# A change to a kernel

A Trainium2 kernel in Tile for eight cores. Each change is traced through the code before it is run; then its result is given, and at the end why.

## The inputs

From the reference program:

~~~python
D_MODEL = 1024
BATCH = 1
SEQ = 256
DEPTH = 2
HEAD_DIM = 64
Q_BLOCK = 128
MLA_HEADS = 4
MLA_Q_RANK = 256
MLA_KV_RANK = 128
MLA_NOPE = 64
MLA_ROPE = 32
MLA_QK = MLA_NOPE + MLA_ROPE
MLA_V = 64
ROPE_THETA = 10000.0
SWA_Q_HEADS = 8
SWA_KV_HEADS = 2
SWA_WINDOW = 128
SB_HEADS = 4
WIDTH_A = MLA_HEADS * MLA_V
WIDTH_B = SWA_Q_HEADS * HEAD_DIM
WIDTH_C = SB_HEADS * HEAD_DIM
MIX_WIDTH = WIDTH_A + WIDTH_B + WIDTH_C
COLS_A = MLA_Q_RANK + MLA_KV_RANK + MLA_ROPE
COLS_B = (SWA_Q_HEADS + 2 * SWA_KV_HEADS) * HEAD_DIM
COLS_C = 3 * SB_HEADS * HEAD_DIM
IN_COLS = COLS_A + COLS_B + COLS_C
D_FF = 2816
N_EXPERTS = 8
TOP_K = 2
D_FF_EXPERT = 3584
MOE_BLOCK = 256
N_DENSE = (DEPTH + 1) // 2
N_MOE = DEPTH // 2
RMS_EPS = 1e-6
NEG = -1e30
kernel_name = "hybrid_mla_swa_stickbreaking_moe"
_drawn_inputs = setup_float32
def setup_float32(seed: int = 0) -> dict:
    keys = jax.random.split(jax.random.key(0), 22)
    def nrm(i, shape, scale):
        return jax.random.normal(keys[i], shape, jnp.float32) * scale
    def gain(i, shape):
        return 1.0 + nrm(i, shape, 0.02)
    L = DEPTH
    return {
        "x": nrm(0, (BATCH, SEQ, D_MODEL), 1.0),
        "attn_norm_g": gain(1, (L, D_MODEL)),
        "w_in": nrm(2, (L, D_MODEL, IN_COLS), D_MODEL ** -0.5),
        "mla_cq_norm_g": gain(3, (L, MLA_Q_RANK)),
        "mla_w_uq": nrm(4, (L, MLA_Q_RANK, MLA_HEADS * MLA_QK), MLA_Q_RANK ** -0.5),
        "mla_ckv_norm_g": gain(5, (L, MLA_KV_RANK)),
        "mla_w_ukv": nrm(6, (L, MLA_KV_RANK, MLA_HEADS * (MLA_NOPE + MLA_V)), MLA_KV_RANK ** -0.5),
        "mla_qn_g": gain(7, (L, MLA_QK)),
        "mla_kn_g": gain(8, (L, MLA_QK)),
        "swa_qn_g": gain(9, (L, HEAD_DIM)),
        "swa_kn_g": gain(10, (L, HEAD_DIM)),
        "swa_sinks": nrm(11, (L, SWA_Q_HEADS), 1.0),
        "out_norm_g": gain(12, (L, MIX_WIDTH)),
        "w_out": nrm(13, (L, MIX_WIDTH, D_MODEL), MIX_WIDTH ** -0.5),
        "ffn_norm_g": gain(14, (L, D_MODEL)),
        "dense_w_gate": nrm(15, (N_DENSE, D_MODEL, D_FF), D_MODEL ** -0.5),
        "dense_w_up": nrm(16, (N_DENSE, D_MODEL, D_FF), D_MODEL ** -0.5),
        "dense_w_down": nrm(17, (N_DENSE, D_FF, D_MODEL), D_FF ** -0.5),
        "router_w": nrm(18, (N_MOE, D_MODEL, N_EXPERTS), D_MODEL ** -0.5),
        "moe_w_gate": nrm(19, (N_MOE, N_EXPERTS, D_MODEL, D_FF_EXPERT), D_MODEL ** -0.5),
        "moe_w_up": nrm(20, (N_MOE, N_EXPERTS, D_MODEL, D_FF_EXPERT), D_MODEL ** -0.5),
        "moe_w_down": nrm(21, (N_MOE, N_EXPERTS, D_FF_EXPERT, D_MODEL), D_FF_EXPERT ** -0.5),
    }
def setup_float32(seed=0):
    import zlib
    import numpy as np
    out = dict(_drawn_inputs(seed))
    spreads = {}
    factors = {'mla_cq_norm_g': 5.825,
     'mla_ckv_norm_g': 3.363,
     'mla_qn_g': 6.924,
     'mla_kn_g': 4.023,
     'swa_qn_g': 3.949,
     'swa_kn_g': 2.982,
     'ffn_norm_g': 2.784}
    for name, (base, spread) in spreads.items():
        noise = np.random.default_rng([zlib.crc32(name.encode()), seed]).standard_normal(out[name].shape)
        drawn = base * np.exp(spread * noise) if base else spread * noise
        out[name] = __import__('jax').numpy.asarray(drawn.astype(out[name].dtype))
    for name, factor in factors.items():
        out[name] = (out[name] * factor).astype(out[name].dtype)
    return out
def setup_inputs():
    return {k: jnp.asarray(v).astype(jnp.bfloat16) for k, v in setup_float32(0).items()}
~~~

## The kernel

This version passes the check below. Parts that the changes do not touch are left out, as marked.

~~~python
import numpy as np
from contextlib import ExitStack
from concourse import mybir
import concourse.bass as bass
F32 = mybir.dt.float32
F16 = mybir.dt.float16
BF = mybir.dt.bfloat16
AF = mybir.ActivationFunctionType
OP = mybir.AluOpType
AX = mybir.AxisListType
GROUP = [list(range(8))]
EPS = 1e-6
CAP = 128
NEG = -float(2 ** 99)
def input_shard_spec():
    e = ("core_a", "core_b", "hbm")
    return {
        "moe_w_gate": (None, e, None, None),
        "moe_w_up": (None, e, None, None),
        "moe_w_down": (None, e, None, None),
        "dense_w_gate": (None, None, e),
        "dense_w_up": (None, None, e),
        "dense_w_down": (None, e, None),
        "w_out": (None, None, e),
    }
def _tables():
    p = np.arange(128)
    t = {}
    C = {}
# ... lines 30 to 33 left out
    for r in range(8):
# ... lines 35 to 57 left out
        for n, a in parts.items():
            C[n] = (off, off + a.shape[1])
            off += a.shape[1]
        arrs.append(np.concatenate([np.ascontiguousarray(b16).view(np.float32)] + [a.astype(np.float32) for a in parts.values()], 1))
    glob = np.zeros((128, 256 + 128 + 128 + 256), np.float16)
    glob[:, 0:128] = np.eye(128)
# ... lines 64 to 68 left out
    glob[:, 512:768] = np.arange(1, 257)[None, :]
    return np.stack(arrs), C, off, glob
def kernel(tc, ins, outs):
    nc = tc.nc
    V, A, G, PE, SP = nc.vector, nc.scalar, nc.gpsimd, nc.tensor, nc.sync
# ... lines 74 to 81 left out
    with tc.sbuf_pool(name="per", bufs=1) as per:
        s_ps = ExitStack()
        psum = s_ps.enter_context(tc.psum_pool(name="psum", bufs=8))
        def table(name):
            tc.keep_in_program_order(A.preload_act_table_set(name))
        table("natural_log_exp_and_others")
        def ps(dt=F32, name="ps"):
            return psum.tile([128, 2048 // (4 if dt == F32 else 2)], dt, tag="ps", name=name)
        GU = [per.tile([128, 8, 512], BF, name=f"gu{i}", tag=f"gu{i}") for i in range(14)]
        s_w1, s_l0, s_l1 = ExitStack(), ExitStack(), ExitStack()
        W1p = s_w1.enter_context(tc.sbuf_pool(name="W1p", bufs=1, side="right"))
        tab = W1p.tile([128, TW], F32, name="tab")
        glb = per.tile([128, 768], F16, name="glb")
        oh8 = per.tile([128, 8], F32, name="oh8")
        id32 = per.tile([128, 128], F32, name="id32")
        id16 = glb[:, 0:128]
        x_own = per.tile([128, 2, 128], F32, name="x_own")
        epsc = per.tile([128, 1], F32, name="epsc")
        V.memset(epsc[:], EPS)
        def c(n, lo=0, hi=None):
            a, z = C[n]
            if n in ("cmask", "smask", "nmask", "swab"):
                return tab[:, 0:576].bitcast(BF)[:, a + lo:(a + hi if hi is not None else z)]
            return tab[:, a + lo:(a + hi if hi is not None else z)]
        prev = []
        def pre(out, in_, depth=4):
            d = SP.dma_start(out=out, in_=in_)
            if len(prev) >= depth:
                tc.add_manual_dep(d.ins, prev[-depth].name, mybir.DependencyInfo(mybir.DependencyClass.Sync, mybir.DependencyReason.DATA), reason="few loads in flight")
            prev.append(d.ins)
        def load_w1(pool, l):
            w1 = pool.tile([128, 8, 800], BF, name=f"w1_{l}", tag=f"BIG{l}")
            wi = ins["w_in"]
            def ld(dst0, n, src):
                f = pre if l else (lambda o, i: SP.dma_start(out=o, in_=i))
                f(w1[:, :, dst0:dst0 + n], wi[l, :, src].rearrange("(k p) c -> p k c", p=128))
# ... lines 118 to 125 left out
        def load_small(eng):
            S = {}
            gl = per.tile([128, 2, 3], BF, name="gl")
            gb = per.tile([128, 2, 320], BF, name="gb")
            snk = per.tile([128, 2], BF, name="snk")
# ... lines 131 to 133 left out
            glf = per.tile([128, 2, 3], F32, name="glf")
# ... lines 135 to 138 left out
            snf = per.tile([128, 2], F32, name="snf")
            G.tensor_scalar(out=snf[:], in0=snk[:], scalar1=-1.0, scalar2=None, op0=OP.mult)
            return glf, gb, snf
        def load_late(eng):
            go = per.tile([128, 2, 8], BF, name="go")
            og = ins["out_norm_g"]
            for l in range(2):
                eng.dma_start(out=go[0:64, l, :], in_=og[l, 256:768].rearrange("(r p) -> p r", p=64))
                eng.dma_start(out=go[64:128, l, 0:4], in_=og[l, 0:256].rearrange("(r p) -> p r", p=64))
                eng.dma_start(out=go[64:128, l, 4:8], in_=og[l, 768:1024].rearrange("(r p) -> p r", p=64))
            gf = per.tile([128, 3, 128], BF, name="gf")
            eng.dma_start(out=gf[:, 0:2, :], in_=ins["ffn_norm_g"][:, bass.ds(pid * 128, 128)].unsqueeze(0).to_broadcast([128, 2, 128]))
            eng.dma_start(out=gf[:, 2, :], in_=ins["attn_norm_g"][1:2, bass.ds(pid * 128, 128)].to_broadcast([128, 128]))
            return go, gf
        def load_uw(pool, l):
            uq = pool.tile([128, 2, 96], BF, name=f"uq_{l}")
            pre(uq[:], ins["mla_w_uq"][l, :, bass.ds(h_ * 96, 96)].rearrange("(k p) c -> p k c", p=128))
            ukv = pool.tile([128, 128], BF, name=f"ukv_{l}")
            pre(ukv[:], ins["mla_w_ukv"][l, :, bass.ds(h_ * 128, 128)])
            return uq, ukv
        def load_wo(pool, l, go, tag):
            wo = pool.tile([128, 8, 128], BF, name=f"wo_{l}", tag=tag)
            pre(wo[0:64, :, :], ins["w_out"][l, 256:768, :].rearrange("(r p) c -> p r c", p=64))
            pre(wo[64:128, 0:4, :], ins["w_out"][l, 0:256, :].rearrange("(r p) c -> p r c", p=64))
            pre(wo[64:128, 4:8, :], ins["w_out"][l, 768:1024, :].rearrange("(r p) c -> p r c", p=64))
            return wo
        def rstd(out, in_, n):
            A.activation(out, in_, AF.Ln, bias=epsc[0:out.shape[0], :], scale=1.0 / n)
            A.activation(out, out, AF.Exp, scale=-0.5)
        def allgather(out, mine, stream=None):
            with tc.collective(replica_groups=GROUP, shared_outs=[out], sems=1) as cc:
                (r,) = cc.sems
                inc = cc.remote_dma_broadcast_einops(out, mine, remote_sem=r, repeat="R p f -> S p R f")
                cc.wait_inc(r, inc, acquire=[out])
        def alltoall(out, mine):
            with tc.collective(replica_groups=GROUP, shared_outs=[out], sems=1) as cc:
                (r,) = cc.sems
                inc = cc.remote_dma_broadcast_einops(out, mine, remote_sem=r, rearrange="R P S F -> S P R F")
                cc.wait_inc(r, inc, acquire=[out])
        def bcast_row(pool, r2, name):
            p = ps(name="psR")
            for blk in range(2):
                PE.matmul(p[:, blk * 128:(blk + 1) * 128], lhsT=r2[:, blk:blk + 1].to_broadcast([128, 128]), rhs=id32[:], start=True, stop=True)
            o = pool.tile([128, 256], F32, name=name, tag="Rb")
            V.tensor_copy(o[:], p[:, 0:256])
            return o
        def ttr(out, in0, in1, op0, op1, accum, scale=1.0, init=0.0):
            V.tensor_tensor_reduce(out=out, in0=in0, in1=in1, scale=scale, scalar=init, op0=op0, op1=op1, accum_out=accum)
        def attention(pool, W, l, H, ss):
            def T(shape, dt, name, tag=None):
                return pool.tile(shape, dt, name=f"{name}_{l}", tag=f"{tag or name}_{l}")
# ... lines 190 to 193 left out
            QD = F32 if l == 0 else F16
# ... lines 195 to 205 left out
            def proj(out, hh, col, n, q, hi_only=False):
                for k in range(8):
                    for i in range(1 if hi_only else nh):
                        PE.matmul(out, lhsT=w1[:, k, col:col + n], rhs=hh[i][:, k, q], start=(k == 0 and i == 0), stop=(k == 7 and (hi_only or i == nh - 1)))
# ... lines 210 to 239 left out
            def tokmajor(blk):
                p = ps(name="psB")
                for k in range(8):
                    for i, h in enumerate(H):
                        n = 288 if i == 0 else 160
                        PE.matmul(p[:, 0:n], lhsT=h[:, k, blk * 128:(blk + 1) * 128], rhs=w1[:, k, 384:384 + n], start=(k == 0 and i == 0), stop=(k == 7 and i == nh - 1))
                psB.append(p)
            tokmajor(0)
            psD = ps(name="psD")
            for t in range(2):
                PE.matmul(psD[:, 0:1], lhsT=sqA[:, t * 128:(t + 1) * 128], rhs=glb[:, 385:386], start=(t == 0), stop=(t == 1))
            for blk in range(2):
                PE.matmul(psD[:, 1 + blk:2 + blk], lhsT=sqA[:, 256 + blk * 128:384 + blk * 128], rhs=glb[:, 256:257], start=True, stop=True)
            psQ = ps(name="psQ")
            CQ = [cqh, cql][:nh]
            CK = [ckh, ckl][:nh]
            for t in range(2):
                for i, q in enumerate(CQ):
                    PE.matmul(psQ[:, 0:96], lhsT=q[:, t, :], rhs=uq[:, t, :], start=(t == 0 and i == 0), stop=(t == 1 and i == nh - 1))
            for blk in range(2):
                for i, q in enumerate(CK):
                    PE.matmul(psQ[:, 128 + blk * 128:256 + blk * 128], lhsT=q[:, blk * 128:(blk + 1) * 128], rhs=ukv[:], start=(i == 0), stop=(i == nh - 1))
            psZ = ps(name="psZ")
            PE.matmul(psZ[:, 0:256], lhsT=kT[:, 256:384], rhs=kT[:, 0:256], start=True, stop=True)
            tokmajor(1)
            w3 = T([128, 3], F32, "w3")
            V.scalar_tensor_tensor(out=w3[:], in0=psD[:, 0:3], scalar=1.0 / 128, in1=re[:, 1, :], op0=OP.mult, op1=OP.add)
            lw = T([128, 3], F32, "lw")
            f3 = T([128, 3], F32, "f3")
            g3 = T([128, 3], F32, "g3")
            A.activation(lw[:], w3[:], AF.Ln)
            A.activation(f3[:], lw[:], AF.Exp, scale=-0.5)
            A.activation(g3[:], lw[:], AF.Exp, scale=0.5)
            az = T([128, 256], F32, "az")
            zs = T([128, 256], F32, "zs")
            A.activation(az[:], psZ[:, 0:256], AF.Abs, scale=rq8[:])
            A.activation(az[:], az[:], AF.Exp, scale=-1.0)
            A.activation(az[:], az[:], AF.Ln, bias=1.0)
            junk = T([128, 128], F32, "junk")
            S3 = T([128, 3], F32, "S3")
            A.activation(junk[:, 0:96], psQ[:, 0:96], AF.Square, accum_out=S3[:, 0:1])
            for blk in range(2):
                kn = psQ[:, 128 + blk * 128:192 + blk * 128]
                A.activation(junk[:, 0:64], kn, AF.Square, accum_out=S3[:, 1 + blk:2 + blk])
            sp2 = T([128, 2], F32, "sp2")
            n4 = T([128, 2, 2], F32, "n4")
            def sums(blk):
                pe = psB[blk][:, 0:32]
                A.activation(junk[:, 0:32], pe, AF.Square, accum_out=sp2[:, blk:blk + 1])
            sums(0)
            sums(1)
            V.tensor_tensor(out=sp2[:], in0=sp2[:], in1=w3[:, 1:3], op=OP.mult)
            rg = T([128, 2], F32, "rg")
            rr = T([128, 2], F32, "rr")
            V.tensor_tensor(out=rr[:], in0=r2, in1=r2, op=OP.mult)
            V.tensor_tensor(out=sp2[:], in0=sp2[:], in1=rr[:], op=OP.mult)
            V.tensor_tensor(out=S3[:, 1:3], in0=S3[:, 1:3], in1=sp2[:], op=OP.add)
            V.scalar_tensor_tensor(out=S3[:], in0=w3[:], scalar=96 * EPS, in1=S3[:], op0=OP.mult, op1=OP.add)
            A.activation(S3[:], S3[:], AF.Ln, scale=1.0 / 96)
            A.activation(S3[:], S3[:], AF.Exp, scale=-0.5)
            V.tensor_tensor(out=rg[:], in0=g3[:, 1:3], in1=r2, op=OP.mult)
            V.scalar_tensor_tensor(out=zs[:], in0=psZ[:, 0:256], scalar=rq8[:], in1=c("nmask"), op0=OP.mult, op1=OP.add)
            V.scalar_tensor_tensor(out=az[:], in0=zs[:], scalar=0.0, in1=az[:], op0=OP.max, op1=OP.add)
            G.tensor_tensor(out=zs[:], in0=zs[:], in1=az[:], op=OP.subtract)
            qr = T([128, 3, 96], QD, "qr")
            V.tensor_tensor(out=rg[:], in0=rg[:], in1=S3[:, 1:3], op=OP.mult)
            for blk in range(2):
                V.scalar_tensor_tensor(out=qr[:, 1 + blk, 64:96], in0=psB[blk][:, 0:32], scalar=rg[:, blk:blk + 1], in1=gb[:, l, 160:192], op0=OP.mult, op1=OP.mult)
            V.scalar_tensor_tensor(out=qr[:, 0, :], in0=psQ[:, 0:96], scalar=S3[:, 0:1], in1=gb[:, l, 0:96], op0=OP.mult, op1=OP.mult)
            rt = T([128, 3, 64], F32, "rt")
            cs = c("cs").rearrange("p (a b) -> p a b", a=3)
# ... lines 311 to 313 left out
            for blk in range(2):
                V.scalar_tensor_tensor(out=qr[:, 1 + blk, 0:64], in0=psQ[:, 128 + blk * 128:192 + blk * 128], scalar=S3[:, 1 + blk:2 + blk], in1=gb[:, l, 96:160], op0=OP.mult, op1=OP.mult)
            V.tensor_tensor(out=qr[:, :, 64:96], in0=rt[:, :, 0:32], in1=rt[:, :, 32:64], op=OP.add)
            pT = ps(QD, name="pT")
            for i in range(3):
                PE.transpose(pT[0:96, i * 128:(i + 1) * 128], qr[:, i, :], idq)
            for blk in range(2):
                for j in range(2):
                    cc_ = psB[blk][:, 32 + j * 64:96 + j * 64]
                    A.activation(junk[:, 64:128], cc_, AF.Square, accum_out=n4[:, blk, j:j + 1])
            V.scalar_tensor_tensor(out=n4[:], in0=n4[:], scalar=1.0 / 64, in1=re[:, 1, 1:3].unsqueeze(2).to_broadcast([128, 2, 2]), op0=OP.mult, op1=OP.add)
            A.activation(n4[:], n4[:], AF.Ln)
            A.activation(n4[:], n4[:], AF.Exp, scale=-0.5)
            qT = T([96, 384], QD, "qT")
            A.activation(qT[:], pT[0:96, 0:384], AF.Copy)
            spm = T([128, 256], F32, "spm")
            V.tensor_tensor(out=spm[:], in0=az[:], in1=c("smask"), op=OP.mult)
            cum = T([128, 256], F32, "cum", "sqA")
            V.tensor_tensor_scan(out=cum[:], data0=glb[:, 256:257].to_broadcast([128, 256]), data1=spm[:], initial=0.0, op0=OP.mult, op1=OP.add)
            nT = T([128, 1], F32, "nT")
            V.tensor_scalar(out=nT[:], in0=cum[:, 255:256], scalar1=-1.0, scalar2=None, op0=OP.mult)
            V.tensor_tensor(out=zs[:], in0=zs[:], in1=cum[:], op=OP.add)
            eZ = T([128, 256], F16, "eZ")
            A.activation(eZ[:], zs[:], AF.Exp, bias=nT[:])
            psS = ps(name="psS")
            PE.matmul(psS[:, 0:256], lhsT=qT[:, 0:128], rhs=qT[:, 128:384], start=True, stop=True)
            wq = T([128, 4, 64], QD, "wq")
            for blk in range(2):
                for j in range(2):
                    V.scalar_tensor_tensor(out=wq[:, blk * 2 + j, :], in0=psB[blk][:, 32 + j * 64:96 + j * 64], scalar=n4[:, blk, j:j + 1], in1=gb[:, l, 192 + j * 64:256 + j * 64], op0=OP.mult, op1=OP.mult)
            pT2 = ps(QD, name="pT2")
            for i in range(4):
                PE.transpose(pT2[0:64, i * 128:(i + 1) * 128], wq[:, i, :], idq)
            wT = T([64, 4, 128], QD, "wT")
            A.activation(wT[:], pT2[0:64, 0:512].rearrange("p (a b) -> p a b", a=4), AF.Copy)
            vs = T([128, 2, 128], F16, "vs")
            va = T([128, 2, 64], F16, "va")
            for blk in range(2):
                A.activation(vs[:, blk, :], psB[blk][:, 160:288], AF.Copy, scale=r2[:, blk:blk + 1])
                A.activation(va[:, blk, :], psQ[:, 192 + blk * 128:256 + blk * 128], AF.Copy, scale=f3[:, 1 + blk:2 + blk])
            sc = 96.0 ** -0.5
            sA = T([128, 256], F32, "sA", "spm")
            mA = T([128, 1], F32, "mA")
            lA = T([128, 1], F32, "lA")
            eA = T([128, 256], F16, "eA")
            ttr(sA[:], psS[:, 0:256], c("cmask"), OP.add, OP.min, mA[:], scale=-sc, init=3e38)
            A.activation(eA[:], sA[:], AF.Exp, bias=mA[:], scale=-1.0, accum_out=lA[:])
            V.reciprocal(out=lA[:], in_=lA[:])
            dA = T([128, 3, 128], F16, "dA")
            V.tensor_scalar(out=dA[:, 0, :], in0=id16, scalar1=lA[:], scalar2=None, op0=OP.mult)
            psW = ps(name="psW")
            PE.matmul(psW[:, 0:128], lhsT=wT[:, 0, :], rhs=wT[:, 1, :], start=True, stop=True)
            PE.matmul(psW[:, 128:384], lhsT=wT[:, 2, :], rhs=wT[:, 1::2, :], start=True, stop=True)
            sW = T([128, 384], F32, "sW", "wT")
            eW = T([128, 384], F16, "eW")
            mW = T([128, 2], F32, "mW")
            lW = T([128, 2], F32, "lW")
            kW = T([128, 2], F32, "kW")
            for j, sl in enumerate((slice(0, 128), slice(128, 384))):
                ttr(sW[:, sl], psW[:, sl], c("swab")[:, sl], OP.add, OP.min, mW[:, j:j + 1], scale=-0.125, init=nsnk)
                A.activation(eW[:, sl], sW[:, sl], AF.Exp, bias=mW[:, j:j + 1], scale=-1.0, accum_out=lW[:, j:j + 1])
            V.tensor_scalar(out=kW[:], in0=mW[:], scalar1=nsnk, scalar2=None, op0=OP.subtract)
            A.activation(kW[:], kW[:], AF.Exp)
            V.tensor_tensor(out=lW[:], in0=lW[:], in1=kW[:], op=OP.add)
            V.reciprocal(out=lW[:], in_=lW[:])
            for j in range(2):
                V.tensor_scalar(out=dA[:, 1 + j, :], in0=id16, scalar1=lW[:, j:j + 1], scalar2=None, op0=OP.mult)
            sT = T([128, 7, 128], F16, "sT")
            psOm = ps(name="psOm")
            psOw = ps(name="psOw")
            ptZ = ps(F16, name="ptZ")
            for i in range(2):
                PE.transpose(ptZ[:, i * 128:(i + 1) * 128], eZ[:, i * 128:(i + 1) * 128], id16)
            V.tensor_copy(sT[:, 2:4, :], ptZ[:, 0:256].rearrange("p (a b) -> p a b", a=2))
            for i in range(2):
                PE.matmul(psOm[64:128, 128:256], lhsT=vs[:, i, 64:128], rhs=sT[:, 2 + i, :], start=(i == 0), stop=(i == 1))
            ptA = ps(name="ptA")
            for i in range(2):
                PE.matmul(ptA[:, i * 128:(i + 1) * 128], lhsT=eA[:, i * 128:(i + 1) * 128], rhs=dA[:, 0, :], start=True, stop=True)
# ... lines 393 to 419 left out
            ev32 = pool.tile([128, 8, 132], F32, name=f"evo_{l}", tag=f"T1_{l}")
# ... lines 421 to 438 left out
        def share_h(pool, g, tag, add=None):
            hm = pool.tile([128, 2, 128], F16, name=f"hm_{tag}", tag="hm")
            pay = pool.tile([128, 130], F32, name=f"payh_{tag}", tag="payh")
            sst = pool.tile([128, 2], F32, name=f"sst_{tag}")
            pt = ps(F16, name="pth")
            for blk in range(2):
                if add is not None:
                    V.tensor_tensor(out=x_own[:, blk, :], in0=x_own[:, blk, :], in1=add[:, blk * 128:(blk + 1) * 128], op=OP.add)
                V.tensor_tensor(out=hm[:, blk, :], in0=x_own[:, blk, :], in1=g, op=OP.mult)
                A.activation(ps(name="junkx")[:, 0:128], x_own[:, blk, :], AF.Square, accum_out=sst[:, blk:blk + 1])
                PE.transpose(pt[:, blk * 128:(blk + 1) * 128], hm[:, blk, :], id16)
            V.tensor_copy(pay[:].bitcast(F16)[:, 0:256], pt[:, 0:256])
            V.tensor_copy(pay[:, 128:130], sst[:])
            ev32 = per.tile([128, 8, 130], F32, name=f"evh_{tag}", tag="T2")
            ev = ev32[:].bitcast(F16)
            allgather(ev32[:], pay[:])
            ss = pool.tile([128, 2], F32, name=f"ssh_{tag}")
            V.tensor_reduce(out=ss[:], in_=ev32[:, :, 128:130].rearrange("p r j -> p j r"), axis=AX.X, op=OP.add)
            return ev, ss
        def reduce_cols(pool, pay3, tag):
            ev3 = pool.tile([128, 8, 256], F16, name=f"ev3_{tag}", tag="T3")
            alltoall(ev3[:], pay3[:])
            px = ps(name="px")
            for R in range(8):
                PE.matmul(px[:, 0:256], lhsT=id16, rhs=ev3[:, R, :], start=(R == 0), stop=(R == 7))
            return px
        L0 = s_l0.enter_context(tc.sbuf_pool(name="L0", bufs=1, side="right"))
        xt = L0.tile([128, 2, 1024], BF, name="xt", tag="T1_0")
        xin = ins["x"][0].rearrange("(t p) d -> p t d", p=128)
        g0 = L0.tile([128, 8], BF, name="g0")
        for blk in range(2):
            SP.dma_start(out=xt[:, blk, :], in_=xin[:, blk, :])
        A.dma_start(out=glb[:], in_=glob_d[:])
        A.dma_start(out=g0[:], in_=ins["attn_norm_g"][0, :].rearrange("(k p) -> p k", p=128))
        w1_0 = load_w1(L0, 0)
        A.dma_start(out=id32[:], in_=eye_d[:])
        glf, gb, snf = load_small(G)
        uq, ukv = load_uw(L0, 0)
        pre(tab[:], tab_d[bass.ds(pid, 1), :, :].rearrange("o p f -> p (o f)"))
        xo = L0.tile([128, 2, 128], BF, name="xo")
        go, gf = load_late(G)
# ... lines 480 to 482 left out
        dg = L0.tile([128, 8, 704], BF, name="dg")
# ... lines 484 to 486 left out
        dd = L0.tile([128, 3, 1024], BF, name="dd")
# ... lines 488 to 490 left out
        rw = per.tile([128, 8, 8], BF, name="rw")
        A.dma_start(out=rw[:], in_=ins["router_w"][0].rearrange("(k p) e -> p k e", p=128))
        def load_gu(i):
            w = ins["moe_w_gate" if i % 2 == 0 else "moe_w_up"]
            for k in range(0, 8, 2):
                pre(GU[i][:, k:k + 2, :], w[0, 0, k * 128:(k + 2) * 128, (i // 2) * 512:(i // 2 + 1) * 512].rearrange("(k p) c -> p k c", p=128))
        wdin = ins["moe_w_down"][0, 0].rearrange("(f p) d -> p f d", p=128)
        D = {}
        def load_d(pool, name, hf, f0, n, tag=None):
            t = pool.tile([128, n, 512], BF, name=name, tag=tag or name)
            for f in range(0, n, 2):
                pre(t[:, f:f + 2, :], wdin[:, f0 + f:f0 + f + 2, hf * 512:(hf + 1) * 512])
            for f in range(n):
                D[hf, f0 + f] = t[:, f, :]
# ... lines 505 to 512 left out
        g0f = L0.tile([128, 8], F32, name="g0f")
        V.tensor_copy(g0f[:], g0[:])
        V.tensor_copy(x_own[:], xo[:])
        ss0 = L0.tile([128, 2], F32, name="ss0")
        idb = per.tile([128, 128], BF, name="idb")
        V.tensor_copy(idb[:], id16)
        hh = per.tile([128, 8, 256], F16, name="hh", tag="T2")
        hl = L0.tile([128, 8, 256], F16, name="hl", tag="T3")
# ... lines 521 to 530 left out
        junk0 = L0.tile([128, 1024], BF, name="junk0", tag="wT_0")
        for blk in range(2):
            A.activation(junk0[:], xt[:, blk, :], AF.Square, accum_out=ss0[:, blk:blk + 1])
        attention(L0, W0, 0, [hh, hl], ss0[:])
        ev, ss = share_h(L0, gf[:, 0, :], "f0")
# ... lines 536 to 539 left out
        act = L0.tile([128, 3, 256], F16, name="act", tag="wT_0")
        for f, fs in enumerate(sizes):
            pg, pu = ps(name="pg"), ps(name="pu")
# ... lines 543 to 545 left out
            t = L0.tile([128, 256], F32, name=f"ffg{f}", tag=("zs_0", "az_0", "spm_0")[f])
# ... lines 547 to 550 left out
        pay3 = L0.tile([128, 8, 256], F16, name="pay3", tag="BIG0")
        for blk in range(2):
            for hf in range(2):
                py = ps(name="py")
# ... lines 555 to 558 left out
                if hf == 0:
                    V.tensor_scalar(out=dst, in0=src, scalar1=ss[:, blk:blk + 1], scalar2=None, op0=OP.mult)
                else:
                    A.activation(dst, src, AF.Copy, scale=ss[:, blk:blk + 1])
        px = reduce_cols(L0, pay3, "f0")
        ev1, ss1 = share_h(per, gf[:, 2, :], "a1", add=px)
        s_l0.close()
        L1a = tc.sbuf_pool(name="L1a", bufs=1)
# ... lines 567 to 571 left out
        attention(A1, W1, 1, [ev1[:, :, 0:256]], ss1[:])
        V.tensor_copy(oh8[:], c("oh"))
        s_a1.close()
        s_w1.close()
        M = s_l1.enter_context(tc.sbuf_pool(name="M", bufs=1))
        load_d(M, "D1b", 1, 8, 8)
        hm = M.tile([128, 2, 128], F16, name="hm_m")
        ev, ss = share_h(per, gf[:, 1, :], "m")
        rm = M.tile([128, 2], F32, name="rm")
        rstd(rm[:], ss[:], 1024)
        s_ps.close()
        psum = s_ps.enter_context(tc.psum_pool(name="psm", bufs=1))
        def pm(tag, dt=F32, name="pm"):
            return psum.tile([128, 2048 // (4 if dt == F32 else 2)], dt, tag=tag, name=name)
        pgu = [pm(f"g{i}", name=f"pgu{i}") for i in range(3)]
        for t in pgu:
            V.memset(t[:], 0.0)
        pl = pm("m", name="pl")
        for blk in range(2):
            for k in range(8):
                PE.matmul(pl[:, blk * 8:blk * 8 + 8], lhsT=ev[:, k, blk * 128:(blk + 1) * 128], rhs=rw[:, k, :], start=(k == 0), stop=(k == 7))
        def small(name, shape=(2, 8), dt=F32):
            return M.tile([128] + list(shape), dt, name=name)
        lg, top, msk, gte = small("lg"), small("top"), small("msk"), small("gte")
        nm1, den = small("nm1", (2,)), small("den", (2,))
        m16 = small("m16", dt=F16)
        for blk in range(2):
            V.tensor_scalar(out=lg[:, blk, :], in0=pl[:, blk * 8:blk * 8 + 8], scalar1=rm[:, blk:blk + 1], scalar2=None, op0=OP.mult)
            V.max(out=top[:, blk, :], in_=lg[:, blk, :])
            V.tensor_scalar(out=m16[:, blk, :], in0=lg[:, blk, :], scalar1=top[:, blk, 1:2], scalar2=None, op0=OP.is_ge)
        U = glb[:, 128:256]
        ones = glb[:, 256:384]
        pp = pm("y3", name="pp")
        for blk in range(2):
            PE.matmul(pp[:, 16:24], lhsT=ones, rhs=m16[:, blk, :], start=(blk == 0), stop=(blk == 1))
        PE.matmul(pp[:, 0:8], lhsT=U, rhs=m16[:, 0, :], start=True, stop=True)
        PE.matmul(pp[:, 8:16], lhsT=ones, rhs=m16[:, 0, :], start=True, stop=False)
        PE.matmul(pp[:, 8:16], lhsT=U, rhs=m16[:, 1, :], start=False, stop=True)
        pos = small("pos", (3, 8))
        V.tensor_copy(pos[:, 2, :], pp[:, 16:24])
        V.scalar_tensor_tensor(out=pos[:, 0:2, :], in0=pp[:, 0:16].rearrange("p (a e) -> p a e", a=2), scalar=1.0, in1=m16[:], op0=OP.add, op1=OP.mult)
        own3 = small("own3", (3, 8))
        ow = small("ow", (3,))
        V.tensor_tensor(out=own3[:], in0=pos[:], in1=oh8[:].unsqueeze(1).to_broadcast([128, 3, 8]), op=OP.mult)
        V.tensor_reduce(out=ow[:], in_=own3[:], axis=AX.X, op=OP.add)
        iota = glb[:, 512:768]
        P = small("P", (2, 256), BF)
        for blk in range(2):
            V.tensor_scalar(out=P[:, blk, :], in0=iota, scalar1=ow[:, blk:blk + 1], scalar2=None, op0=OP.is_equal)
        cnt = small("cnt", (2,), mybir.dt.int32)
        mx = small("mx", (1,))
        G.tensor_scalar(out=cnt[:, 0:1], in0=ow[:, 2:3], scalar1=1.0, scalar2=None, op0=OP.max)
        V.tensor_reduce(out=mx[:], in_=pos[:, 2, :], axis=AX.X, op=OP.max)
        V.tensor_scalar(out=mx[:], in0=mx[:], scalar1=128.5, scalar2=127.0, op0=OP.is_ge, op1=OP.mult)
        V.tensor_scalar(out=cnt[:, 1:2], in0=mx[:], scalar1=1.0, scalar2=None, op0=OP.add)
        cv = nc.values_load(cnt[0:1, 0:1], engines=[mybir.EngineType.PE], min_val=1, max_val=256)
        cv2 = nc.values_load(cnt[0:1, 1:2], engines=[mybir.EngineType.PE], min_val=1, max_val=128)
        sreg, sreg2 = PE.shape_register(0), PE.shape_register(1)
        PE.move_shape([sreg], [[(1, cv)]])
        PE.move_shape([sreg2], [[(1, cv2)]])
        def dyn(ap, reg=sreg):
            return ap.shape_from_register(reg)
        hn = M.tile([128, 2, 1024], BF, name="hn")
        for blk in range(2):
            pt = pm(f"y{blk}", F16, name="ptm")
            for k in range(8):
                PE.transpose(pt[:, k * 128:(k + 1) * 128], ev[:, k, blk * 128:(blk + 1) * 128], id16)
            for hf in range(2):
                A.activation(hn[:, blk, hf * 512:(hf + 1) * 512], pt[:, hf * 512:(hf + 1) * 512], AF.Copy, scale=rm[:, blk:blk + 1])
        hs = M.tile([128, 8, 256], BF, name="hs")
        for k in range(0, 8, 2):
            pg = pm(("y2", "m", "y0", "y1")[k // 2], name="pgat")
            V.memset(pg[:], 0.0)
            for kk in range(2):
                for blk in range(2):
                    PE.matmul(dyn(pg[:, kk * 256:(kk + 1) * 256]), lhsT=hn[:, blk, (k + kk) * 128:(k + kk + 1) * 128], rhs=dyn(P[:, blk, :]), start=(blk == 0), stop=(blk == 1))
            dst = hs[:, k:k + 2, :].rearrange("p a b -> p (a b)")
            if k % 4 == 0:
                V.tensor_copy(dst, pg[:])
            else:
                A.activation(dst, pg[:], AF.Copy)
        V.tensor_scalar(out=nm1[:], in0=top[:, :, 0], scalar1=-1.0, scalar2=None, op0=OP.mult)
        V.tensor_tensor(out=den[:], in0=top[:, :, 1], in1=nm1[:], op=OP.add)
        A.activation(den[:], den[:], AF.Exp)
        for blk in range(2):
            A.activation(gte[:, blk, :], lg[:, blk, :], AF.Exp, bias=nm1[:, blk:blk + 1])
        table("silu_and_others")
        V.tensor_scalar(out=den[:], in0=den[:], scalar1=1.0, scalar2=None, op0=OP.add)
        V.reciprocal(out=den[:], in_=den[:])
        for blk in range(2):
            V.tensor_scalar(out=gte[:, blk, :], in0=gte[:, blk, :], scalar1=den[:, blk:blk + 1], scalar2=None, op0=OP.mult)
        aT = M.tile([128, 28, 256], BF, name="aT")
        PgT = M.tile([128, 2, 8, 256], BF, name="PgT")
        def slot_map(e):
            pt = pm("m", BF, name="ptg")
            for blk in range(2):
                Pg = M.tile([128, 256], BF, name=f"Pg{e}{blk}", tag=f"Pg{blk}")
                G.tensor_scalar(out=Pg[:], in0=iota, scalar1=pos[:, blk, e:e + 1], scalar2=gte[:, blk, e:e + 1], op0=OP.is_equal, op1=OP.mult)
                for sb in range(2):
                    PE.transpose(pt[:, sb * 256 + blk * 128:sb * 256 + (blk + 1) * 128], Pg[:, sb * 128:(sb + 1) * 128], idb[:])
            A.activation(PgT[:, :, e, :], pt[:, 0:512].rearrange("p (s t) -> p s t", s=2), AF.Copy)
        for f in range(28):
            p = pgu[f % 3]
            for i in range(2):
                for k in range(8):
                    PE.matmul(dyn(p[:, i * 256:(i + 1) * 256]), lhsT=GU[(f // 4) * 2 + i][:, k, (f % 4) * 128:(f % 4 + 1) * 128], rhs=dyn(hs[:, k, :]), start=(k == 0), stop=(k == 7))
            st = M.tile([128, 256], F16, name=f"st{f}", tag=f"st{f % 3}")
            A.activation(st[:], p[:, 0:256], AF.Silu)
            V.tensor_tensor(out=aT[:, f, :], in0=st[:], in1=p[:, 256:512], op=OP.mult)
            if f % 3 == 2 and f // 3 < 8:
                slot_map(f // 3)
        load_d(per, "D1c", 1, 16, 8, "gu0")
        load_d(per, "D1d", 1, 24, 4, "gu1")
        yT = per.tile([128, 8, 256], BF, name="yT", tag="gu2")
        y = per.tile([128, 8, 2, 128], BF, name="y", tag="gu3")
        for hf in range(2):
            yp = [pm(f"y{hf * 2 + j}", name="yp") for j in range(2)]
            for t in yp:
                V.memset(t[:], 0.0)
            for f in range(28):
                for d in range(4):
                    PE.matmul(dyn(yp[d // 2][:, (d % 2) * 256:(d % 2 + 1) * 256]), lhsT=D[hf, f][:, d * 128:(d + 1) * 128], rhs=dyn(aT[:, f, :]), start=(f == 0 and d % 2 == 0), stop=(f == 27), skip_group_check=True)
            V.tensor_copy(yT[:, hf * 4:hf * 4 + 2, :].rearrange("p a b -> p (a b)"), yp[0][:])
            A.activation(yT[:, hf * 4 + 2:hf * 4 + 4, :].rearrange("p a b -> p (a b)"), yp[1][:], AF.Copy)
            pt = pm(f"g{hf}", BF, name="pty")
            for d in range(4):
                for sb in range(2):
                    PE.transpose(pt[:, d * 256 + sb * 128:d * 256 + (sb + 1) * 128], yT[:, hf * 4 + d, sb * 128:(sb + 1) * 128], idb[:])
            for j in range(2):
                dst = y[:, hf * 4 + j * 2:hf * 4 + j * 2 + 2].rearrange("p a s b -> p (a s b)")
                if j == 0:
                    V.tensor_copy(dst, pt[:, 0:512])
                else:
                    A.activation(dst, pt[:, 512:1024], AF.Copy)
        ey = per.tile([128, 8, 256], BF, name="ey", tag="gu4")
        alltoall(ey[:], y[:].rearrange("p r s b -> p r (s b)"))
        xf = M.tile([128, 2, 128], BF, name="xf")
        px = pm("m", name="px")
        for blk in range(2):
            for sb in range(2):
# ... lines 712 to 716 left out
        V.tensor_tensor(out=xf[:], in0=x_own[:], in1=px[:, 0:256].rearrange("p (a b) -> p a b", a=2), op=OP.add)
        ef = per.tile([128, 8, 256], BF, name="ef", tag="gu5")
        allgather(ef[:], xf[:].rearrange("p b c -> p (b c)"))
        eo = per.tile([128, 2, 8, 128], BF, name="eo", tag="gu6")
        outv = outs[0][0].rearrange("(t p) c -> p t c", p=128)
        for blk in range(2):
# ... lines 723 to 727 left out
~~~

## The check

Each version is built for the chip and then run in the instruction-level simulator with its race detector on. The run must end, and the outputs must be finite and agree with the reference within bounds. A version can fail by a data race, a semaphore race, a deadlock, NaN or inf, wrong values, a read of memory that it has not written, or a refusal by the build. The simulator fills memory that was never written with NaN and refuses most reads of bytes that still belong to an earlier tile. Tile gives a tile its slot at its first write; tiles of one tag take their slots in the order in which the code first writes them, while other ready work may be reordered; a deadlock over slots is found when the kernel is built.

## Change 1, to the kernel above

~~~diff
--- before.py
+++ after.py
@@ -267,40 +267,46 @@
             lw = T([128, 3], F32, "lw")
             f3 = T([128, 3], F32, "f3")
             g3 = T([128, 3], F32, "g3")
+            junk = T([128, 128], F32, "junk")
+            S3 = T([128, 3], F32, "S3")
+            sp2 = T([128, 2], F32, "sp2")
+            n4 = T([128, 2, 2], F32, "n4")
+            rr = T([128, 2], F32, "rr")
+            V.tensor_tensor(out=rr[:], in0=r2, in1=r2, op=OP.mult)
+            V.tensor_tensor(out=rr[:], in0=rr[:], in1=w3[:, 1:3], op=OP.mult)
+            def sums(blk):
+                for j in range(2):
+                    A.activation(junk[:, 64:128], psB[blk][:, 32 + j * 64:96 + j * 64], AF.Square, accum_out=n4[:, blk, j:j + 1])
+                A.activation(junk[:, 0:32], psB[blk][:, 0:32], AF.Square, accum_out=sp2[:, blk:blk + 1])
+            sums(0)
+            A.activation(junk[:, 0:96], psQ[:, 0:96], AF.Square, accum_out=S3[:, 0:1])
+            for blk in range(2):
+                A.activation(junk[:, 0:64], psQ[:, 128 + blk * 128:192 + blk * 128], AF.Square, accum_out=S3[:, 1 + blk:2 + blk])
             A.activation(lw[:], w3[:], AF.Ln)
-            A.activation(f3[:], lw[:], AF.Exp, scale=-0.5)
             A.activation(g3[:], lw[:], AF.Exp, scale=0.5)
+            sums(1)
+            V.scalar_tensor_tensor(out=n4[:], in0=n4[:], scalar=1.0 / 64, in1=re[:, 1, 1:3].unsqueeze(2).to_broadcast([128, 2, 2]), op0=OP.mult, op1=OP.add)
+            A.activation(n4[:], n4[:], AF.Ln)
+            A.activation(n4[:], n4[:], AF.Exp, scale=-0.5)
+            V.tensor_tensor(out=sp2[:], in0=sp2[:], in1=rr[:], op=OP.mult)
+            V.tensor_tensor(out=S3[:, 1:3], in0=S3[:, 1:3], in1=sp2[:], op=OP.add)
+            V.scalar_tensor_tensor(out=S3[:], in0=w3[:], scalar=96 * EPS, in1=S3[:], op0=OP.mult, op1=OP.add)
+            A.activation(S3[:], S3[:], AF.Ln, scale=1.0 / 96)
+            A.activation(S3[:], S3[:], AF.Exp, scale=-0.5)
+            wq = T([128, 4, 64], QD, "wq")
+            for blk in range(2):
+                for j in range(2):
+                    V.scalar_tensor_tensor(out=wq[:, blk * 2 + j, :], in0=psB[blk][:, 32 + j * 64:96 + j * 64], scalar=n4[:, blk, j:j + 1], in1=gb[:, l, 192 + j * 64:256 + j * 64], op0=OP.mult, op1=OP.mult)
+            pT2 = ps(QD, name="pT2")
+            for i in range(4):
+                PE.transpose(pT2[0:64, i * 128:(i + 1) * 128], wq[:, i, :], idq)
             az = T([128, 256], F32, "az")
             zs = T([128, 256], F32, "zs")
             A.activation(az[:], psZ[:, 0:256], AF.Abs, scale=rq8[:])
             A.activation(az[:], az[:], AF.Exp, scale=-1.0)
             A.activation(az[:], az[:], AF.Ln, bias=1.0)
-            junk = T([128, 128], F32, "junk")
-            S3 = T([128, 3], F32, "S3")
-            A.activation(junk[:, 0:96], psQ[:, 0:96], AF.Square, accum_out=S3[:, 0:1])
-            for blk in range(2):
-                kn = psQ[:, 128 + blk * 128:192 + blk * 128]
-                A.activation(junk[:, 0:64], kn, AF.Square, accum_out=S3[:, 1 + blk:2 + blk])
-            sp2 = T([128, 2], F32, "sp2")
-            n4 = T([128, 2, 2], F32, "n4")
-            def sums(blk):
-                pe = psB[blk][:, 0:32]
-                A.activation(junk[:, 0:32], pe, AF.Square, accum_out=sp2[:, blk:blk + 1])
-            sums(0)
-            sums(1)
-            V.tensor_tensor(out=sp2[:], in0=sp2[:], in1=w3[:, 1:3], op=OP.mult)
             rg = T([128, 2], F32, "rg")
-            rr = T([128, 2], F32, "rr")
-            V.tensor_tensor(out=rr[:], in0=r2, in1=r2, op=OP.mult)
-            V.tensor_tensor(out=sp2[:], in0=sp2[:], in1=rr[:], op=OP.mult)
-            V.tensor_tensor(out=S3[:, 1:3], in0=S3[:, 1:3], in1=sp2[:], op=OP.add)
-            V.scalar_tensor_tensor(out=S3[:], in0=w3[:], scalar=96 * EPS, in1=S3[:], op0=OP.mult, op1=OP.add)
-            A.activation(S3[:], S3[:], AF.Ln, scale=1.0 / 96)
-            A.activation(S3[:], S3[:], AF.Exp, scale=-0.5)
             V.tensor_tensor(out=rg[:], in0=g3[:, 1:3], in1=r2, op=OP.mult)
-            V.scalar_tensor_tensor(out=zs[:], in0=psZ[:, 0:256], scalar=rq8[:], in1=c("nmask"), op0=OP.mult, op1=OP.add)
-            V.scalar_tensor_tensor(out=az[:], in0=zs[:], scalar=0.0, in1=az[:], op0=OP.max, op1=OP.add)
-            G.tensor_tensor(out=zs[:], in0=zs[:], in1=az[:], op=OP.subtract)
             qr = T([128, 3, 96], QD, "qr")
             V.tensor_tensor(out=rg[:], in0=rg[:], in1=S3[:, 1:3], op=OP.mult)
             for blk in range(2):
@@ -317,15 +323,13 @@
             pT = ps(QD, name="pT")
             for i in range(3):
                 PE.transpose(pT[0:96, i * 128:(i + 1) * 128], qr[:, i, :], idq)
-            for blk in range(2):
-                for j in range(2):
-                    cc_ = psB[blk][:, 32 + j * 64:96 + j * 64]
-                    A.activation(junk[:, 64:128], cc_, AF.Square, accum_out=n4[:, blk, j:j + 1])
-            V.scalar_tensor_tensor(out=n4[:], in0=n4[:], scalar=1.0 / 64, in1=re[:, 1, 1:3].unsqueeze(2).to_broadcast([128, 2, 2]), op0=OP.mult, op1=OP.add)
-            A.activation(n4[:], n4[:], AF.Ln)
-            A.activation(n4[:], n4[:], AF.Exp, scale=-0.5)
+            V.scalar_tensor_tensor(out=zs[:], in0=psZ[:, 0:256], scalar=rq8[:], in1=c("nmask"), op0=OP.mult, op1=OP.add)
+            V.scalar_tensor_tensor(out=az[:], in0=zs[:], scalar=0.0, in1=az[:], op0=OP.max, op1=OP.add)
+            G.tensor_tensor(out=zs[:], in0=zs[:], in1=az[:], op=OP.subtract)
             qT = T([96, 384], QD, "qT")
             A.activation(qT[:], pT[0:96, 0:384], AF.Copy)
+            wT = T([64, 4, 128], QD, "wT")
+            V.tensor_copy(wT[:], pT2[0:64, 0:512].rearrange("p (a b) -> p a b", a=4))
             spm = T([128, 256], F32, "spm")
             V.tensor_tensor(out=spm[:], in0=az[:], in1=c("smask"), op=OP.mult)
             cum = T([128, 256], F32, "cum", "sqA")
@@ -337,15 +341,10 @@
             A.activation(eZ[:], zs[:], AF.Exp, bias=nT[:])
             psS = ps(name="psS")
             PE.matmul(psS[:, 0:256], lhsT=qT[:, 0:128], rhs=qT[:, 128:384], start=True, stop=True)
-            wq = T([128, 4, 64], QD, "wq")
-            for blk in range(2):
-                for j in range(2):
-                    V.scalar_tensor_tensor(out=wq[:, blk * 2 + j, :], in0=psB[blk][:, 32 + j * 64:96 + j * 64], scalar=n4[:, blk, j:j + 1], in1=gb[:, l, 192 + j * 64:256 + j * 64], op0=OP.mult, op1=OP.mult)
-            pT2 = ps(QD, name="pT2")
-            for i in range(4):
-                PE.transpose(pT2[0:64, i * 128:(i + 1) * 128], wq[:, i, :], idq)
-            wT = T([64, 4, 128], QD, "wT")
-            A.activation(wT[:], pT2[0:64, 0:512].rearrange("p (a b) -> p a b", a=4), AF.Copy)
+            psW = ps(name="psW")
+            PE.matmul(psW[:, 0:128], lhsT=wT[:, 0, :], rhs=wT[:, 1, :], start=True, stop=True)
+            PE.matmul(psW[:, 128:384], lhsT=wT[:, 2, :], rhs=wT[:, 1::2, :], start=True, stop=True)
+            A.activation(f3[:], lw[:], AF.Exp, scale=-0.5)
             vs = T([128, 2, 128], F16, "vs")
             va = T([128, 2, 64], F16, "va")
             for blk in range(2):
@@ -361,9 +360,6 @@
             V.reciprocal(out=lA[:], in_=lA[:])
             dA = T([128, 3, 128], F16, "dA")
             V.tensor_scalar(out=dA[:, 0, :], in0=id16, scalar1=lA[:], scalar2=None, op0=OP.mult)
-            psW = ps(name="psW")
-            PE.matmul(psW[:, 0:128], lhsT=wT[:, 0, :], rhs=wT[:, 1, :], start=True, stop=True)
-            PE.matmul(psW[:, 128:384], lhsT=wT[:, 2, :], rhs=wT[:, 1::2, :], start=True, stop=True)
             sW = T([128, 384], F32, "sW", "wT")
             eW = T([128, 384], F16, "eW")
             mW = T([128, 2], F32, "mW")
@@ -584,8 +580,6 @@
         def pm(tag, dt=F32, name="pm"):
             return psum.tile([128, 2048 // (4 if dt == F32 else 2)], dt, tag=tag, name=name)
         pgu = [pm(f"g{i}", name=f"pgu{i}") for i in range(3)]
-        for t in pgu:
-            V.memset(t[:], 0.0)
         pl = pm("m", name="pl")
         for blk in range(2):
             for k in range(8):
@@ -595,10 +589,10 @@
         lg, top, msk, gte = small("lg"), small("top"), small("msk"), small("gte")
         nm1, den = small("nm1", (2,)), small("den", (2,))
         m16 = small("m16", dt=F16)
-        for blk in range(2):
-            V.tensor_scalar(out=lg[:, blk, :], in0=pl[:, blk * 8:blk * 8 + 8], scalar1=rm[:, blk:blk + 1], scalar2=None, op0=OP.mult)
+        V.tensor_tensor(out=lg[:], in0=pl[:, 0:16].rearrange("p (a e) -> p a e", a=2), in1=rm[:].unsqueeze(2).to_broadcast([128, 2, 8]), op=OP.mult)
+        for blk in range(2):
             V.max(out=top[:, blk, :], in_=lg[:, blk, :])
-            V.tensor_scalar(out=m16[:, blk, :], in0=lg[:, blk, :], scalar1=top[:, blk, 1:2], scalar2=None, op0=OP.is_ge)
+        V.tensor_tensor(out=m16[:], in0=lg[:], in1=top[:, :, 1:2].to_broadcast([128, 2, 8]), op=OP.is_ge)
         U = glb[:, 128:256]
         ones = glb[:, 256:384]
         pp = pm("y3", name="pp")
@@ -607,28 +601,24 @@
         PE.matmul(pp[:, 0:8], lhsT=U, rhs=m16[:, 0, :], start=True, stop=True)
         PE.matmul(pp[:, 8:16], lhsT=ones, rhs=m16[:, 0, :], start=True, stop=False)
         PE.matmul(pp[:, 8:16], lhsT=U, rhs=m16[:, 1, :], start=False, stop=True)
-        pos = small("pos", (3, 8))
-        V.tensor_copy(pos[:, 2, :], pp[:, 16:24])
-        V.scalar_tensor_tensor(out=pos[:, 0:2, :], in0=pp[:, 0:16].rearrange("p (a e) -> p a e", a=2), scalar=1.0, in1=m16[:], op0=OP.add, op1=OP.mult)
-        own3 = small("own3", (3, 8))
-        ow = small("ow", (3,))
-        V.tensor_tensor(out=own3[:], in0=pos[:], in1=oh8[:].unsqueeze(1).to_broadcast([128, 3, 8]), op=OP.mult)
-        V.tensor_reduce(out=ow[:], in_=own3[:], axis=AX.X, op=OP.add)
+        cnt = small("cnt", (1,), mybir.dt.int32)
+        cnt2 = small("cnt2", (1,), mybir.dt.int32)
+        cf = small("cf", (2,))
+        j8 = small("j8", (2, 8))
+        ttr(j8[:, 0, :], pp[:, 16:24], oh8[:], OP.mult, OP.add, cf[:, 0:1])
+        V.tensor_scalar(out=cnt[:, 0:1], in0=cf[:, 0:1], scalar1=1.0, scalar2=None, op0=OP.max)
+        pos = small("pos", (2, 8))
+        V.scalar_tensor_tensor(out=pos[:], in0=pp[:, 0:16].rearrange("p (a e) -> p a e", a=2), scalar=1.0, in1=m16[:], op0=OP.add, op1=OP.mult)
+        ow = small("ow", (2,))
         iota = glb[:, 512:768]
         P = small("P", (2, 256), BF)
         for blk in range(2):
+            ttr(j8[:, blk, :], pos[:, blk, :], oh8[:], OP.mult, OP.add, ow[:, blk:blk + 1])
+        for blk in range(2):
             V.tensor_scalar(out=P[:, blk, :], in0=iota, scalar1=ow[:, blk:blk + 1], scalar2=None, op0=OP.is_equal)
-        cnt = small("cnt", (2,), mybir.dt.int32)
-        mx = small("mx", (1,))
-        G.tensor_scalar(out=cnt[:, 0:1], in0=ow[:, 2:3], scalar1=1.0, scalar2=None, op0=OP.max)
-        V.tensor_reduce(out=mx[:], in_=pos[:, 2, :], axis=AX.X, op=OP.max)
-        V.tensor_scalar(out=mx[:], in0=mx[:], scalar1=128.5, scalar2=127.0, op0=OP.is_ge, op1=OP.mult)
-        V.tensor_scalar(out=cnt[:, 1:2], in0=mx[:], scalar1=1.0, scalar2=None, op0=OP.add)
         cv = nc.values_load(cnt[0:1, 0:1], engines=[mybir.EngineType.PE], min_val=1, max_val=256)
-        cv2 = nc.values_load(cnt[0:1, 1:2], engines=[mybir.EngineType.PE], min_val=1, max_val=128)
         sreg, sreg2 = PE.shape_register(0), PE.shape_register(1)
         PE.move_shape([sreg], [[(1, cv)]])
-        PE.move_shape([sreg2], [[(1, cv2)]])
         def dyn(ap, reg=sreg):
             return ap.shape_from_register(reg)
         hn = M.tile([128, 2, 1024], BF, name="hn")
@@ -641,7 +631,6 @@
         hs = M.tile([128, 8, 256], BF, name="hs")
         for k in range(0, 8, 2):
             pg = pm(("y2", "m", "y0", "y1")[k // 2], name="pgat")
-            V.memset(pg[:], 0.0)
             for kk in range(2):
                 for blk in range(2):
                     PE.matmul(dyn(pg[:, kk * 256:(kk + 1) * 256]), lhsT=hn[:, blk, (k + kk) * 128:(k + kk + 1) * 128], rhs=dyn(P[:, blk, :]), start=(blk == 0), stop=(blk == 1))
@@ -660,13 +649,18 @@
         V.reciprocal(out=den[:], in_=den[:])
         for blk in range(2):
             V.tensor_scalar(out=gte[:, blk, :], in0=gte[:, blk, :], scalar1=den[:, blk:blk + 1], scalar2=None, op0=OP.mult)
+        V.tensor_reduce(out=cf[:, 1:2], in_=pp[:, 16:24], axis=AX.X, op=OP.max)
+        V.tensor_scalar(out=cf[:, 1:2], in0=cf[:, 1:2], scalar1=128.5, scalar2=127.0, op0=OP.is_ge, op1=OP.mult)
+        V.tensor_scalar(out=cnt2[:], in0=cf[:, 1:2], scalar1=1.0, scalar2=None, op0=OP.add)
+        cv2 = nc.values_load(cnt2[0:1, 0:1], engines=[mybir.EngineType.PE], min_val=1, max_val=128)
+        PE.move_shape([sreg2], [[(1, cv2)]])
         aT = M.tile([128, 28, 256], BF, name="aT")
         PgT = M.tile([128, 2, 8, 256], BF, name="PgT")
         def slot_map(e):
             pt = pm("m", BF, name="ptg")
             for blk in range(2):
                 Pg = M.tile([128, 256], BF, name=f"Pg{e}{blk}", tag=f"Pg{blk}")
-                G.tensor_scalar(out=Pg[:], in0=iota, scalar1=pos[:, blk, e:e + 1], scalar2=gte[:, blk, e:e + 1], op0=OP.is_equal, op1=OP.mult)
+                V.tensor_scalar(out=Pg[:], in0=iota, scalar1=pos[:, blk, e:e + 1], scalar2=gte[:, blk, e:e + 1], op0=OP.is_equal, op1=OP.mult)
                 for sb in range(2):
                     PE.transpose(pt[:, sb * 256 + blk * 128:sb * 256 + (blk + 1) * 128], Pg[:, sb * 128:(sb + 1) * 128], idb[:])
             A.activation(PgT[:, :, e, :], pt[:, 0:512].rearrange("p (s t) -> p s t", s=2), AF.Copy)
@@ -687,7 +681,7 @@
         for hf in range(2):
             yp = [pm(f"y{hf * 2 + j}", name="yp") for j in range(2)]
             for t in yp:
-                V.memset(t[:], 0.0)
+                tc.keep_in_program_order(V.memset(t[:], 0.0))
             for f in range(28):
                 for d in range(4):
                     PE.matmul(dyn(yp[d // 2][:, (d % 2) * 256:(d % 2 + 1) * 256]), lhsT=D[hf, f][:, d * 128:(d + 1) * 128], rhs=dyn(aT[:, f, :]), start=(f == 0 and d % 2 == 0), stop=(f == 27), skip_group_check=True)
~~~

### Trace

**Step 1. The diff, hunk by hunk.**
- Attention, first hunk: `junk`, `S3`, `sp2`, `n4`, `rr` are created earlier. `sums` now fills `n4` too. The `n4` and `S3` chains, `wq` and `pT2` (tag `ps`) move ahead of `az`. `f3` leaves this place, and `zs`/`az` work moves down.
- Second hunk: old `n4` code goes, the `zs`/`az` trio lands after `pT`, and `wT` is copied by VectorE.
- Third and fourth: `psW` (tag `ps`) is first written before `vs`/`va`; `f3` is computed there.
- MoE: the memsets of `pgu` (tags g0 to g2) go.
- Router: `lg` and `m16` become single `tensor_tensor` operations.
- Counts: `cnt`, `cnt2`, `cf`, `j8`; `pos` shrinks to (2, 8) and `ow` to (2,); `ttr` replaces the reduction.
- Gather: `V.memset(pg[:], 0.0)` goes (tags y2, m, y0, y1).
- `cv2` and `move_shape` for `sreg2` move after the gate weights.
- `slot_map`: `Pg` moves from GpSimd to VectorE.
- The `yp` memsets get `keep_in_program_order`.

**Step 2. Does the arithmetic on `sp2` and `n4` survive?** Formerly sp2·w3·r2². Now `rr` is r2², then r2²·w3[:, 1:3], and `sp2` is multiplied by it: the same product. `sums(0)` writes `n4[:, 0, 0:2]`, `sp2[:, 0:1]`; `sums(1)` writes the other halves. Both precede the VectorE line reading all of `n4`. `S3` columns 0, 1 and 2 each receive an accumulator before the add. Every byte has a writer under its own name.

**Step 3. Is `f3` read before its new write?** The printed reader is `scale=f3[:, 1 + blk:2 + blk]` in the `va` copy, directly after `A.activation(f3[:], lw[:], AF.Exp, scale=-0.5)`. `lw` is not overwritten between. `g3` stays ahead of `rg`. The trio on `zs` precedes `spm`, `cum` and `eZ`, so those inputs are also ready.

**Step 4. Slots of tag `ps`: can `psW` deadlock?** From `psB[0]` the first writes run psB0, psD, psQ, psZ, psB1, pT2, pT, psS, psW; the ninth needs a slot back. `psD` is finished after `w3`, and `psZ` after the `zs` line. If it had to take psB0's slot, psB0's last readers are the `vs` copies, on ScalarE; they need `r2` and psB0, not psW. No cycle follows. `sW` shares tag `wT`; `wT` is written first, and its last readers, the `psW` matmuls, precede `sW`. The `wT` copy on VectorE reads one PSUM operand and writes SBUF, which is legal.

**Step 5. Router operations.** `lg` reads `pl[:, 0:16]`, written by both `blk` groups, as (2, 8); `rm` broadcasts to (2, 8). There is one PSUM input. `top[:, :, 1:2]` broadcasts over 8, and both halves of `top` come from `V.max`. `m16` is F16 and holds 0 or 1. This closes.

**Step 6. Counts.** `ttr(j8[:, 0, :], pp[:, 16:24], oh8[:], ...)` sums count times one-hot into `cf[:, 0:1]`, which matches the old `ow[:, 2]`. Then `cnt` is at least 1 and is read by `values_load`. The later `j8` overwrite is an ordinary VectorE dependency. `cf[:, 1:2]` reduces `pp[:, 16:24]` later: tag y3 has no other printed tile until `yp` at hf = 1, so `pp` is still held. `cnt2` feeds `cv2` before the printed loops that follow. Lines 712 to 716 are left out; nothing is concluded about them. `Pg` on VectorE reads SBUF only.

**Step 7. What did the gather memset provide?** The matmul writes `dyn(pg[:, kk * 256:(kk + 1) * 256])`, and `PE.move_shape([sreg], [[(1, cv)]])` gives its column count as cv. The readers use no register: `V.tensor_copy(dst, pg[:])` and `A.activation(dst, pg[:], AF.Copy)` take all 512 columns.

Is cv 256? `cnt` is the number of tokens routed to the core's expert: 256 tokens times two choices is 512 over eight experts, 64 on average. Two distinct experts per token mean at most two of the eight cores can reach 256, so other cores have cv below 256. For an illustrative cv of 64, `kk = 0` writes columns 0 to 63 and `kk = 1` writes 256 to 319. Columns 64 to 255 and 320 to 511 receive nothing from this tile.

**Step 8. Whose bytes are those?** First trip, k = 0: tag y2 has had no earlier tile in the new pool `psm`; `pp` was y3, `pl` m, `ptm` y0 and y1. The bank was part of the closed `psum` pool, whose eight slots used the eight banks, so the uncovered columns hold an earlier tile's bytes or were not written. Second trip, k = 2, tag m: `pl` wrote only columns 0 to 15 there; the columns past cv belong to it or to older tiles. k = 4 and k = 6, tags y0 and y1: `ptm` filled the 2 KiB bank, and its bytes remain past cv.

Could the matmul's start flag cover them? The Trainium skill's PSUM page says that a first matmul clears the written bits over the bank but leaves the data in bytes it does not write. So the bits are reset, but no new data lands in columns 64 to 255. Nothing else printed writes them under the name `pg`.

**Step 9. Is the garbage harmless downstream?** `hs` past cv is read by `dyn(hs[:, k, :])`, only cv columns, so those values would not reach the result. That answers the values question, but not the read itself: `V.tensor_copy(dst, pg[:])` reads the uncovered bytes in the full copy, and the check refuses it.

**Step 10. The `pgu` memsets.** The same pattern: `dyn(p[:, i * 256:(i + 1) * 256])` writes cv columns, while `A.activation(st[:], p[:, 0:256], AF.Silu)` and the multiply by `p[:, 256:512]` read full widths. At f = 0, 1, 2 banks g0 to g2 have only cv columns of each half under `pgu`. At f = 14 and f = 27 the same tiles g2 and g0 are rewritten to the same cv extent, so the tails remain uncovered. This is a second instance, met later, since it needs `hs`.

**Step 11. The `yp` memsets.** They remain, so full reads `yp[0][:]` and `yp[1][:]` are covered. The program-order wrapper only keeps VectorE issue order; the memset's tile wait is on prior readers of the same tag, which come earlier in the code. Nothing circular appears.

**Step 12. Weighing.** The attention reorder, router and counts trace clean. The removed memsets leave full-width reads over register-sized writes; at least six cores must meet it whatever the schedule, first at the `pg` copy of k = 0 (or another early `pg` trip), then at `pgu`. The forecast is a refused read of bytes that the current tile never wrote. The residual doubt is whether leftover finite data would be tolerated; the check's stated rule says it would not be.

Verdict before the run: it reads memory that it has not written, or goes out of bounds (chance of passing: 7 in 100).

### Result

The version read memory that it had not written, or went out of bounds.

~~~text
concourse.bass_interp.WorkerFailure: Worker process crashed during simulation: 1 (exit code 1), 2 (exit code 1), 3 (exit code 1), 4 (exit code 1), 5 (exit code 1), 6 (exit code 1), 7 (exit code 1), 8 (exit code 1)
Worker 1 raised RuntimeError: Attempt to read data for psum tensor pgat_1280 (id: 75) accessed memory that's potentially conflicting with
- py_774 (line 89, id: 37)
- psC_894 (line 89, id: 45)
- psS_1026 (line 89, 
~~~

## Trying a fix

Steps 7 to 9 found this: `pgat_1280` (id 75) is `pg`, read whole beyond cv; `py_774` (37), `psC_894` (45) and `psS_1026` own stale bytes, and the message is cut there. Step 10 names the same slip in `pgu`. A fill of both before their matmuls is owed.

~~~diff
--- before.py
+++ after.py
@@ -581,4 +581,6 @@
             return psum.tile([128, 2048 // (4 if dt == F32 else 2)], dt, tag=tag, name=name)
         pgu = [pm(f"g{i}", name=f"pgu{i}") for i in range(3)]
+        for t in pgu:
+            V.memset(t[:], 0.0)
         pl = pm("m", name="pl")
         for blk in range(2):
@@ -632,4 +634,5 @@
         for k in range(0, 8, 2):
             pg = pm(("y2", "m", "y0", "y1")[k // 2], name="pgat")
+            V.memset(pg[:], 0.0)
             for kk in range(2):
                 for blk in range(2):
~~~

Each `pg` and `pgu` bank is now written whole before its register-sized matmuls, so the full-width reads find zeros past cv, as in the version that passed. No tile or slot is added. The first fault may have hidden one behind it: the late `move_shape` for `sreg2`, the ordered `yp` memsets, or the new count and router operations. Those trace clean, and the attention part ran before the crash, so the doubt is small. Chance of passing: 88 in 100.

The patched version passed the check.

The run confirms that whole-tile fills, with the rest of change 1 kept, pass the check; the patched version was not run on a chip. The patch cures the fault and gives up one part of the change, the removal of seven VectorE memsets: three on `pgu`, four on `pg`. Both hunks ran together, so neither is proven alone. The `pgu` fills could also stand just before the `for f in range(28)` loop, untested.

## Why change 1 failed

The deciding rule is the check's stated one: the simulator refuses most reads of bytes that still belong to an earlier tile, and the full-width read of `pg[:]` is one of them. A matmul sized by a register writes `cv` columns of each half, and a reader without the register takes the whole tile. Before the change `V.memset(pg[:], 0.0)` and the loop over `pgu` with `V.memset(t[:], 0.0)` gave every column a writer.

Only the checker objects; on a chip the read would change no result, as far as the code shows: later matmuls read `dyn(hs[:, k, :])` and `dyn(aT[:, f, :])`, so the stale tail columns reach no result. Not run.

The trace in hindsight. The forecast was right. Step 7 decided it, by setting `cv` columns against `pg[:]`, and step 8 asked whose bytes the remainder are. The result settles step 8's alternative for the reported read in favour of an earlier tile's bytes, and step 12's doubt about tolerance: the read is refused. Step 10's second instance, the bare `pgu` reads, is not shown by the message; the patched version fills those three tiles as well, so its pass does not show whether they alone would have failed. The pass bears out the clean verdicts on the attention reorder, router and counts in steps 2 to 6, and on the ordered `yp` memsets in step 11. Step 4 partly rests on left-out lines before `tokmajor(0)`.

To carry over. When a memset is removed from a tile that its other writers may fill only in part, as a matmul sized by a shape register does, compare the bytes that they write with those of every later read of the tile; in PSUM a matmul's start flag clears written bits, not the data outside its output.
